# A change to a kernel

A Trainium2 kernel in Tile for eight cores. Each change is traced through the code before it is run; then its result is given, and at the end why.

## The inputs

From the reference program:

~~~python
D_MODEL = 1024
BATCH = 1
SEQ = 256
DEPTH = 2
N_MIXERS = 2
S5_GROUP = 16
S5_GROUPS = D_MODEL // S5_GROUP
S5_STATE = 64
HEAD_DIM = 64
N_HEADS = D_MODEL // HEAD_DIM
D_ATTN = N_HEADS * HEAD_DIM
DILATED_PAIRS = ((128, 1), (512, 4), (2048, 16))
N_DIL_GROUPS = len(DILATED_PAIRS)
ATTN_BLOCK = 128
N_BUCKETS = 32
MAX_DISTANCE = 2048
D_FF = ((8 * D_MODEL // 3 + 127) // 128) * 128
N_EXPERTS = 8
TOP_K = 2
D_FF_EXPERT = 7 * D_MODEL // 2
N_S5_LAYERS = (DEPTH + 1) // 2
N_ATTN_LAYERS = DEPTH // 2
DEEPNORM_ALPHA = (2 * DEPTH) ** 0.25
DEEPNORM_BETA = (8 * DEPTH) ** -0.25
LN_EPS = 1e-5
NEG_INF = -1e30
kernel_name = 'hybrid_s5_dilated_attn_moe_deepnorm'
~~~

The reference program's inputs, by name, type and shape, before any split over the cores:

~~~text
x: bfloat16 [1, 256, 1024]
s5_w_in: bfloat16 [1, 1024, 1024]
s5_a_re: bfloat16 [1, 64, 64]
s5_a_im: bfloat16 [1, 64, 64]
s5_log_dt: bfloat16 [1, 64]
s5_b_re: bfloat16 [1, 64, 64, 16]
s5_b_im: bfloat16 [1, 64, 64, 16]
s5_c_re: bfloat16 [1, 64, 16, 64]
s5_c_im: bfloat16 [1, 64, 16, 64]
s5_d: bfloat16 [1, 1024]
s5_w_glu: bfloat16 [1, 1024, 2048]
attn_w_qkv: bfloat16 [1, 1024, 9216]
attn_w_o: bfloat16 [1, 1024, 1024]
rel_bias: bfloat16 [32, 16]
ffn_w1: bfloat16 [1, 1024, 2816]
ffn_w3: bfloat16 [1, 1024, 2816]
ffn_w2: bfloat16 [1, 2816, 1024]
moe_w_router: bfloat16 [1, 1024, 8]
moe_w1: bfloat16 [1, 8, 1024, 3584]
moe_w3: bfloat16 [1, 8, 1024, 3584]
moe_w2: bfloat16 [1, 8, 3584, 1024]
ln_g: bfloat16 [2, 2, 1024]
ln_b: bfloat16 [2, 2, 1024]
~~~

## The kernel

This version passes the check below. Parts that the changes do not touch are left out, as marked.

~~~python
import math
import numpy as np
import ml_dtypes
import concourse.bass as bass
from concourse import mybir
bf = mybir.dt.bfloat16
f32 = mybir.dt.float32
i32 = mybir.dt.int32
DepSync = mybir.DependencyClass.Sync
DepReason = mybir.DependencyReason.DATA
DependencyInfo = mybir.DependencyInfo
ACT = mybir.ActivationFunctionType
ALU = mybir.AluOpType
AX = mybir.AxisListType
ALPHA = 4 ** 0.25
EPS = 1e-5
NEG = -1e30
DIL = (1, 4, 16)
def input_shard_spec():
    A = ("core_a", "core_b", "hbm")
    B = ("core_a", "core_b")
    return {
# ... lines 23 to 41 left out
def _bucket(d):
    d = np.maximum(d, 0)
    large = 16 + (np.log(np.maximum(d, 1) / 16) / math.log(2048 / 16) * 16).astype(np.int64)
    large = np.minimum(large, 31)
    return np.where(d < 16, d, large).astype(np.int32)
def _consts():
    p = np.arange(128)
    ident = np.eye(128)
    anti = np.eye(128)[::-1]
# ... lines 51 to 65 left out
def _onehot():
    m = np.arange(384)
    d = 255 - m
    oh = np.zeros((33, 3, 384))
    for g, dil in enumerate(DIL):
        ok = (d >= 0) & (d % dil == 0)
        if dil == 1:
            ok &= d <= 128
        b = _bucket(np.maximum(d, 0))
        oh[b[ok], g, m[ok]] = 1
        oh[32, g, ~ok] = NEG
    return oh.reshape(33, 1152).astype(ml_dtypes.bfloat16)
def kernel(tc, ins, outs):
    nc = tc.nc
    ET = mybir.EngineType
    G = [list(range(8))]
    V, SC, GP, PE = nc.vector, nc.scalar, nc.gpsimd, nc.tensor
    R1, R3, R2, RP, END = 0, 57344, 114688, 172032, 211456
    with tc.sbuf_pool(name="arena", bufs=1) as A, tc.psum_pool(name="ps", bufs=1) as PS, \
            tc.manual_schedule(engines={ET.SP, ET.PE, ET.Activation, ET.DVE}):
        off = {}
        class Region:
            def __init__(self, lo, hi):
                self.at, self.hi = lo, hi
            def __call__(self, shape, dt, name, n=1):
                off[name] = self.at
                size = (int(np.prod(shape[1:])) * (2 if dt == bf else 4) + 31) // 32 * 32
                out = []
                for i in range(n):
                    assert self.at + size <= self.hi, (name, self.at, size, self.hi)
                    out.append(A.tile(shape, dt, name="%s%d" % (name, i), offset=self.at))
                    self.at += size
                return out if n > 1 else out[0]
        def bank(name):
            return PS.tile([128, 512], f32, name=name, tag="a", bufs=3)
        def bbank(name):
            return PS.tile([128, 1024], bf, name=name, tag="a", bufs=3)
        def wide(name):
            return PS.tile([128, 1024], f32, name=name, tag="w", bufs=2)
        def exchange(dst, src, pat, kind):
            with tc.collective(replica_groups=G, shared_outs=[dst], sems=1) as cc:
                (r,) = cc.sems
                n = cc.remote_dma_broadcast_einops(dst, src, remote_sem=r, **{kind: pat})
                cc.wait_inc(r, n, acquire=[dst])
        def ag(dst, src):
            exchange(dst, src, "R p f -> S p R f", "repeat")
        def ag_rows(dst, src):
            exchange(dst, src, "R a b d -> S (R a) b d", "repeat")
        def a2a(dst, src):
            exchange(dst, src, "R p S c -> S p R c", "rearrange")
        chain = []
        def load(out, in_, depth=3):
            i = nc.sync.dma_start(out=out, in_=in_)
            if len(chain) >= depth:
                tc.add_manual_dep(i.ins, chain[-depth].ins.name, DependencyInfo(DepSync, DepReason))
            chain.append(i)
        def stt(out, a, s, b, op0=ALU.mult, op1=ALU.add):
            V.scalar_tensor_tensor(out, a, s, b, op0, op1)
        S1, S3, S2, SP_ = Region(R1, R3), Region(R3, R2), Region(R2, RP), Region(RP, END)
        pid_s = nc.sync.partition_id()
        pid_v = nc.vector.partition_id()
# ... lines 127 to 132 left out
        SC.dma_start(out=a4[:, 0], in_=ins["s5_a_re"][0].rearrange("(j g) p -> (g p) j", j=4))
# ... lines 134 to 139 left out
        GP.dma_start(out=cst[:, 0:488], in_=ctab[:, 0:488])
        ident, iota = cst[:, 0:128], cst[:, 128:384]
        mskb = cst[:, 384:416].rearrange("p (j g) -> p j g", j=4)
        mskc = cst[:, 416:424]
        low8 = cst[:, 424:488].rearrange("p (e f) -> p e f", e=8)
        cst2 = cst[:, 488:872]
        anti, tri, eyes = cst[:, 488:616], cst[:, 616:744], cst[:, 744:872]
# ... lines 147 to 150 left out
        for c, nm in enumerate(("re", "im")):
            nc.sync.dma_start(out=bri[:, c], in_=ins["s5_b_" + nm][0].rearrange("(j g) p c -> (g p) j c", j=4))
        nc.sync.dma_start(out=win[:], in_=ins["s5_w_in"][0].rearrange("(k p) c -> p k c", p=128))
        for c, nm in enumerate(("re", "im")):
            nc.sync.dma_start(out=cri[:, c], in_=ins["s5_c_" + nm][0].rearrange("g c p -> (g c) p"))
        nc.sync.dma_start(out=dsk[:], in_=ins["s5_d"][0].rearrange("(p o) -> p o", o=1))
        lnrow = S1([64, 128], bf, "lnrow")
        rb = S1([33, 2], bf, "rb")
        oh = S1([33, 1152], bf, "oh")
# ... lines 160 to 166 left out
        GP.dma_start(out=lnrow[0:32, :], in_=ins["ln_g"][:].rearrange("i j (k p) -> (i j k) p", p=128))
        GP.dma_start(out=lnrow[32:64, :], in_=ins["ln_b"][:].rearrange("i j (k p) -> (i j k) p", p=128))
        GP.dma_start(out=oh[:], in_=ohtab[:])
        GP.dma_start(out=rb[0:32, :], in_=ins["rel_bias"][:])
        GP.dma_start(out=cst2, in_=ctab[:, 488:872])
        GP.dma_start(out=wr[:], in_=ins["moe_w_router"][0].rearrange("(k p) e -> p k e", p=128))
        def warm(n):
            for _ in range(n):
                PE.matmul(scratch[:, 0:384], ident, cst[:, 0:384], start=True, stop=True)
        scratch = PS.tile([128, 512], f32, name="scratch", tag="d", bufs=1)
        MAGIC = 12582912.0
        T = lambda n: S1([128, 4], f32, n)
        lre, dt, trn, kk, fr, s2, cs, lrd = (T(n) for n in ("lre", "dt", "trn", "kk", "fr", "s2", "cs", "lrd"))
        abr, abi, den, t1, t2, t3, t4, qr, qi, sn1, sh1 = (T(n) for n in ("abr", "abi", "den", "t1", "t2", "t3", "t4", "qr", "qi", "sn1", "sh1"))
        mag = S3([128, 4], f32, "mag")
        lim = a4[:, 1]
        TB = S3([128, 4, 3, 256], bf, "TB")
# ... lines 184 to 186 left out
        uT = S3([128, 256], bf, "uT")
        BT = S3([128, 8, 128], bf, "BT")
        CT = S3([128, 4, 128], bf, "CT")
        CN = S3([128, 4, 128], bf, "CN")
        dd = S3([128, 128], bf, "dd")
        b1 = S1([128, 4, 16], f32, "b1", 4)
        bb = S1([128, 2, 4, 16], bf, "bb")
        bblk = S1([128, 2, 4, 8, 16], bf, "bblk")
        cblk = S1([128, 2, 8, 64], bf, "cblk")
        dskf = S1([128, 1], f32, "dskf")
        def table_ops(j):
            return [lambda: V.tensor_scalar(rt[j][:], iota, fr[:, j:j + 1], None, ALU.mult),
                    lambda: V.tensor_scalar(rk[j][:], rt[j][:], MAGIC, -MAGIC, ALU.add, ALU.add),
                    lambda: V.tensor_sub(rt[j][:], rt[j][:], rk[j][:])]
        def table_act(j):
            SC.activation(rk[j][:], rt[j][:], ACT.Abs)
            SC.activation(TB[:, j, 2], rt[j][:], ACT.Sin, scale=2 * math.pi)
            SC.activation(TB[:, j, 1], rk[j][:], ACT.Sin, scale=-2 * math.pi, bias=hpi[:])
            SC.activation(TB[:, j, 0], rt[j][:], ACT.Sin, scale=-2 * math.pi)
        def window(j):
            t = TB[:, j, 0]
            return bass.AP(tensor=t.tensor, offset=t.offset, ap=[list(t.ap[0]), [256, 2], [256, 2], [1, 256]])
        def xhalf(a):
            px = bbank("px")
            for k in range(8):
                PE.transpose(px[:, k * 128:(k + 1) * 128], xin[a][:, k * 128:(k + 1) * 128], ident)
            SC.copy(xT[:, :, a * 128:(a + 1) * 128], px[:].rearrange("p (k t) -> p k t", k=8))
# ... lines 214 to 226 left out
        to = [o for j in range(4) for o in table_ops(j)]
# ... lines 228 to 260 left out
        for c in range(2):
            (GP if c else V).tensor_mul(bblk[:, c], bb[:, c].unsqueeze(2).to_broadcast([128, 4, 8, 16]),
                                        mskb.unsqueeze(3).to_broadcast([128, 4, 8, 16]))
# ... lines 264 to 270 left out
        pu = wide("pu")
        for k in range(8):
            PE.matmul(pu[:, 0:256], win[:, k], xT[:, k], start=(k == 0), stop=(k == 7))
        SC.copy(uT[:], pu[:, 0:256])
        pt = bbank("pt_ln")
        PE.transpose(pt[:, 0:64], lnrow[:], ident[0:64, 0:64])
        lnf = SP_([128, 2, 4, 8], f32, "lnf")
        bv = S1([2, 1152], bf, "bv")
        pb = wide("pbias")
        pbs = (pb[0:2, 0:384], pb[0:2, 512:896], pu[0:2, 512:896])
        for g in range(3):
            PE.matmul(pbs[g], rb[:], oh[:, g * 384:(g + 1) * 384], start=True, stop=True)
        SC.copy(lnf[:].rearrange("p a b c -> p (a b c)"), pt[:, 0:64])
        for g in range(3):
            SC.copy(bv[:, g * 384:(g + 1) * 384], pbs[g])
        pb1 = bbank("pb1")
        for i in range(8):
            PE.transpose(pb1[:, i * 128:(i + 1) * 128], bblk[:, i // 4, i % 4].rearrange("p g c -> p (g c)"), ident)
        for c in range(2):
            V.tensor_copy(BT[:, c * 4:c * 4 + 4].rearrange("p a b -> p (a b)"), pb1[:, c * 512:(c + 1) * 512])
        table_act(1)
        py = wide("py")
        bu = S3([128, 2, 256], bf, "bu", 4)
        M = S3([128, 2, 2, 256], bf, "M", 2)
        g_ = S3([128, 2, 256], bf, "g_", 2)
        P_ = S3([128, 2, 2, 256], bf, "P_", 4)
        def bu_mm(j):
            pj = bank("pj")
            PE.matmul(pj[:, 0:256], BT[:, j], uT[:], start=True, stop=True)
            PE.matmul(pj[:, 256:512], BT[:, 4 + j], uT[:], start=True, stop=True)
            SC.copy(bu[j][:].rearrange("p a b -> p (a b)"), pj[:])
        pvs = {}
        def pre(j):
            V.tensor_mul(M[j % 2][:], window(j), bu[j][:].unsqueeze(1).to_broadcast([128, 2, 2, 256]))
            pvs[j] = bank("pv")
            for x_ in range(2):
                PE.matmul(pvs[j][:], ident, M[j % 2][:, :, x_], start=(x_ == 0), stop=(x_ == 1))
        def scan(j):
            mb_ = mag[:, j:j + 1].to_broadcast([128, 256])
            for o in range(2):
                V.tensor_tensor_scan(g_[j % 2][:, o], mb_, pvs[j][:, o * 256:(o + 1) * 256], 0.0, ALU.mult, ALU.add)
        def post(j):
            (V if j == 3 else GP).tensor_mul(P_[j][:], window(j), g_[j % 2][:].unsqueeze(1).to_broadcast([128, 2, 2, 256]))
        def cmm(j):
            for o, w_ in ((0, CT), (1, CN)):
                for x_ in range(2):
                    PE.matmul(py[:, 0:256], w_[:, j], P_[j][:, o, x_], start=False, stop=(j == 3 and o == 1 and x_ == 1))
        bu_mm(0)
        bu_mm(1)
        pre(0)
        pc1 = bbank("pc1")
        for i in range(8):
            PE.transpose(pc1[:, i * 128:(i + 1) * 128], cblk[:, i // 4, (i % 4) * 2:(i % 4) * 2 + 2].rearrange("p g c -> p (g c)"), ident)
        table_act(2)
        pre(1)
        SC.copy(CT[:].rearrange("p b c -> p (b c)"), pc1[:, 0:512])
        SC.activation(CN[:].rearrange("p b c -> p (b c)"), pc1[:, 512:1024], ACT.Copy, scale=-1.0)
        scan(0)
        post(0)
        PE.matmul(py[:, 0:256], dd[:], uT[:], start=True, stop=False)
        bu_mm(2)
        table_act(3)
        pre(2)
        scan(1)
        post(1)
        bu_mm(3)
        cmm(0)
        pre(3)
        scan(2)
        post(2)
        cmm(1)
        scan(3)
        post(3)
        cmm(2)
        cmm(3)
        SC.preload_act_table_set("gelu_apprx_tanh_and_others")
        gT = S3([128, 256], bf, "gT")
        SC.activation(gT[:], py[:, 0:256], ACT.Gelu_apprx_tanh)
        XT = SP_([128, 8, 256], bf, "XT", 2)
# ... lines 350 to 354 left out
        bscr = nc.dram_tensor("bscr", [2, 3, 384], bf)
        bm = SP_([128, 6, 256], bf, "bm")
# ... lines 357 to 360 left out
        qz = S2([128, 3, 2, 256], bf, "qz")
        kT = S2([128, 3, 256], bf, "kT")
        vz = S2([128, 2, 3, 2, 128], bf, "vz")
        pp = S2([128, 768], bf, "pp", 2)
        pT = S2([128, 6, 128], bf, "pT", 2)
        dg = S2([128, 128], bf, "dg", 2)
# ... lines 367 to 369 left out
        fw1 = F2([128, 8, 352], bf, "fw1")
        fw3 = F2([128, 8, 352], bf, "fw3")
        fw2 = F2([128, 3, 1024], bf, "fw2")
        hid = F2([128, 3, 256], bf, "hid")
        fsl = F2([128, 256], bf, "fsl")
        x2c = Region(R2 + 37376, RP)([128, 8, 256], bf, "x2c")
        load(fw1[:], ins["ffn_w1"][0].rearrange("(k p) f -> p k f", p=128))
        load(fw3[:], ins["ffn_w3"][0].rearrange("(k p) f -> p k f", p=128))
        load(fw2[:, 0:2], ins["ffn_w2"][0, 0:256].rearrange("(k p) f -> p k f", p=128))
        load(fw2[0:96, 2], ins["ffn_w2"][0, 256:352])
        wq = ins["attn_w_qkv"][0].rearrange("(k p) (i c) -> p k i c", p=128, i=9)
# ... lines 381 to 387 left out
        w2 = {}
        def load_w2s(which):
            for i in which:
                w2[i] = Region(R2 + i * 7168, RP)([128, 7, 512], bf, "w2_%d_" % i)
                load_w2(i, w2[i])
        def load_w(w_, nm):
            for e in range(2):
                for k in range(8):
                    load(w_[e][k][:], ins[nm][0, e, k * 128:(k + 1) * 128, :])
        def load_w2(i, w):
            h, e, q = i // 4, i // 2 % 2, i % 2
            v = ins["moe_w2"][0, e, :, h * 512:(h + 1) * 512].rearrange("(f p) d -> p f d", p=128)
            for f0, f1 in ((0, 4), (4, 7)):
                load(w[:, f0:f1], v[:, q * 7 + f0:q * 7 + f1])
        W1R = Region(R1, R3)
        w1 = [W1R([128, 1792], bf, "w1_%d_" % e, 8) for e in range(2)]
        load_w(w1, "moe_w1")
        vgs = S3([128, 8, 64], bf, "vgs")
# ... lines 406 to 412 left out
        th = S3([128, 4, 64], f32, "th")
        SC.activation(th[:], vgr[:, 4:8], ACT.Tanh, scale=0.5)
        SC.preload_act_table_set("natural_log_exp_and_others")
        sv = S3([128, 4, 64], f32, "sv")
# ... lines 417 to 422 left out
        ob = SP_([128, 8, 32], bf, "ob", 2)
# ... lines 424 to 430 left out
        def layer_norm(idx, o):
            SC.activation(zz[:, :, 32:64], z[:], ACT.Square)
            V.tensor_copy(zz[:, :, 0:32], z[:])
            pm = bank("pm")
            for k in range(8):
                PE.matmul(pm[:, 0:64], onesm[:], zz[:, k], start=(k == 0), stop=(k == 7))
            SC.activation(rs[:, 0], pm[:, 0:32], ACT.Square)
            V.tensor_sub(zc[:], z[:], pm[:, 0:32].unsqueeze(1).to_broadcast([128, 8, 32]))
            stt(rs[:, 1], pm[:, 32:64], EPS, rs[:, 0], ALU.add, ALU.subtract)
            SC.activation(rs[:, 2], rs[:, 1], ACT.Ln, bias=epsv[:])
            SC.activation(rs[:, 2], rs[:, 2], ACT.Exp, scale=-0.5)
            V.tensor_mul(zc[:], zc[:], lnf[:, 0, idx].unsqueeze(2).to_broadcast([128, 8, 32]))
            V.tensor_mul(zc[:], zc[:], rs[:, 2].unsqueeze(1).to_broadcast([128, 8, 32]))
            V.tensor_add(o[:], zc[:], lnf[:, 1, idx].unsqueeze(2).to_broadcast([128, 8, 32]))
            if idx < 3:
                GP.tensor_add(res[:], zc[:], lnf[:, 1, idx].unsqueeze(2).to_broadcast([128, 8, 32]))
        flat = lambda t: t[:].rearrange("p k t -> p (k t)")
        layer_norm(0, ob[0])
# ... lines 449 to 451 left out
        def kslice(t, k):
            return t[:, :, k * 32:(k + 1) * 32]
        RED = SP_.at
        part = SP_([128, 8, 8, 32], bf, "part")
        got = SP_([128, 8, 256], bf, "got")
        def reduce_to_owner(mk, res):
            for kp in range(4):
                pk = bank("pk")
                for i in range(2):
                    mk(kp * 2 + i, pk[:, i * 256:(i + 1) * 256])
                (V.tensor_copy if kp % 2 else SC.copy)(
                    part[:, :, kp * 2:kp * 2 + 2, :], pk[:].rearrange("p (k s t) -> p s k t", k=2, s=8))
            a2a(got[:], part[:].rearrange("p s k t -> p s (k t)"))
            pr = bank("pr")
            for s in range(8):
                PE.matmul(pr[:, 0:256], ident, got[:, s], start=(s == 0), stop=(s == 7))
            stt(flat(z), flat(res), ALPHA, pr[:, 0:256])
# ... lines 469 to 477 left out
        def ffn2(k, o):
            for f in range(3):
                n = 128 if f < 2 else 96
                PE.matmul(o, fw2[0:n, f, k * 128:(k + 1) * 128], hid[0:n, f], start=(f == 0), stop=(f == 2))
        reduce_to_owner(ffn2, res)
        layer_norm(1, ob[1])
        x2T = XT[0]
        ag(x2T[:], flat(ob[1]))
        GP.memset(qz[:], 0.0)
# ... lines 487 to 496 left out
        for a in range(2):
            pvv = bank("pvv")
# ... lines 499 to 502 left out
            SC.copy(vz[:, a, :, 1, 64:128], pv4[:, :, 1])
        load_w2s((6, 7, 5))
        mx = SP_([128, 4], f32, "mx")
        sm = SP_([128, 4], f32, "sm")
        units = [(qt, h) for qt in (1, 0) for h in range(2)]
        psc = {}
        def scores(u):
            qt, h = units[u]
            nk = 128 * (qt + 1)
            psc[u] = wide("psc")
            for g in range(3):
                o = psc[u][:, g * nk:(g + 1) * nk]
                PE.matmul(o, qz[:, g, h, qt * 128:(qt + 1) * 128], kT[:, g, 0:nk], start=True, stop=False)
                PE.matmul(o, anti, bm[:, h * 3 + g, 256 - nk:256], start=False, stop=True)
        def soft(u):
            qt, h = units[u]
            nk = 128 * (qt + 1)
            V.tensor_reduce(mx[:, u:u + 1], psc[u][:, 0:3 * nk], AX.X, ALU.max, negate=True)
            SC.activation(pp[u % 2][:, 0:3 * nk], psc[u][:, 0:3 * nk], ACT.Exp, bias=mx[:, u:u + 1], accum_out=sm[:, u:u + 1])
            V.reciprocal(sm[:, u:u + 1], sm[:, u:u + 1])
            V.tensor_scalar(dg[u % 2][:], ident, sm[:, u:u + 1], None, ALU.mult)
        po = bank("po")
        def attend(u):
            qt, h = units[u]
            nb = 3 * (qt + 1)
            for b0 in range(0, nb, 3):
                ptp = bank("ptp")
                for b in range(3):
                    PE.matmul(ptp[:, b * 128:(b + 1) * 128], pp[u % 2][:, (b0 + b) * 128:(b0 + b + 1) * 128], dg[u % 2][:], start=True, stop=True)
                (V.tensor_copy if b0 else SC.copy)(pT[u % 2][:, b0:b0 + 3].rearrange("p a b -> p (a b)"), ptp[:, 0:384])
            for b in range(nb):
                g, kt = b // (qt + 1), b % (qt + 1)
                PE.matmul(po[:, qt * 128:(qt + 1) * 128], vz[:, kt, g, h], pT[u % 2][:, b], start=(h == 0 and b == 0), stop=(h == 1 and b == nb - 1))
        scores(0)
        scores(1)
        soft(0)
        for u in range(4):
            if u + 1 < 4:
                soft(u + 1)
            attend(u)
            if u + 2 < 4:
                scores(u + 2)
        V.tensor_copy(oT[:], po[:, 0:256])
        def wo_mm(k, o):
            PE.matmul(o, wo[:, k * 128:(k + 1) * 128], oT[:], start=True, stop=True)
# ... lines 548 to 556 left out
        lg = SP_([16, 2, 8], f32, "lg")
        t8 = SP_([16, 2, 8], f32, "t8")
        cmp_ = SP_([16, 2, 8, 8], f32, "cmp_")
        eq_ = SP_([16, 2, 8, 8], f32, "eq_")
# ... lines 561 to 569 left out
        for b in range(2):
            oth = lg[:, b].unsqueeze(1).to_broadcast([16, 8, 8])
            own = lg[:, b].unsqueeze(2).to_broadcast([16, 8, 8])
            V.tensor_tensor(cmp_[:, b], oth, own, ALU.is_gt)
            V.tensor_tensor(eq_[:, b], oth, own, ALU.is_equal)
            V.tensor_mul(eq_[:, b], eq_[:, b], low8[0:16])
# ... lines 576 to 578 left out
        gs = SP_([16, 2, 8], f32, "gs")
        stt(gs[:], gl[:], 1.0, rk8[:], ALU.add, ALU.mult)
        MP = Region(RED, SP_.hi)
        xg = MP([128, 8, 2, 256], bf, "xg")
        assert MP.at <= SP_.at
        gAll = SP_([128, 2, 8], f32, "gAll")
        ag_rows(gAll[:], gs[:])
        xt3 = Region(off["XT"], off["XT"] + 4096)([16, 2, 1024], bf, "xt3")
# ... lines 587 to 591 left out
        x3 = SP_([128, 2, 1024], bf, "x3")
        print("SP", SP_.at, END)
        ag_rows(x3[:], xt3[:])
# ... lines 595 to 597 left out
        XR = Region(off["XT"], off["XT"] + 8192)
        act0 = XR([128, 14, 256], bf, "act0")
        act1 = Region(R1, R3)([128, 14, 256], bf, "act1")
        eye = SP_([128, 2, 8], f32, "eye")
        V.tensor_copy(eye[:].rearrange("p a b -> p (a b)"), eyes[:, bass.ds(pid_v * 16, 16)])
# ... lines 603 to 611 left out
        ppos = wide("ppos")
# ... lines 613 to 617 left out
        cnt = SP_([1, 8], i32, "cnt")
        cf = SP_([1, 2], f32, "cf")
# ... lines 620 to 622 left out
        S = Region(off["bm"], off["bm"] + 3072)([128, 2, 2, 256], bf, "S")
# ... lines 624 to 627 left out
        V.tensor_scalar(cf[:], ppos[0:1, 4:6], 128.5, None, ALU.is_gt)
        V.tensor_scalar(cnt[:, 2:4], cf[:], 127.0, 1.0, ALU.mult, ALU.add)
        V.tensor_scalar(cnt[:, 4:6], cf[:], 255.0, 1.0, ALU.mult, ALU.add)
        def shapes(eng, lo, top):
            out = []
            for i in range(2):
                n = eng.value_load(cnt[0:1, lo + i:lo + i + 1], min_val=1, max_val=top)
                r = eng.shape_register(3 + lo + i)
                eng.move_shape([r], [[(1, n)]])
                out.append(r)
            return out
        pn = shapes(PE, 0, 256)
        an = shapes(SC, 0, 256)
        vn = shapes(V, 0, 256)
        def dyn(ap, r):
            return ap.shape_from_register(r)
        for k in range(8):
            p_ = wide("pgx")
            for e in range(2):
                for b in range(2):
                    PE.matmul(dyn(p_[:, e * 256:(e + 1) * 256], pn[e]), x3[:, b, k * 128:(k + 1) * 128], dyn(S[:, b, e], pn[e]), start=(b == 0), stop=(b == 1))
            SC.activation(dyn(xg[:, k, 0], an[0]), dyn(p_[:, 0:256], an[0]), ACT.Copy)
            V.tensor_copy(dyn(xg[:, k, 1], vn[1]), dyn(p_[:, 256:512], vn[1]))
# ... lines 651 to 653 left out
        sl = Region(off["z"], off["z"] + 2048)([128, 256], f32, "sl", 2)
        for i in range(2):
            GP.memset(sl[i][:], 0.0)
        acts = (act0, act1)
        it = 0
        sgT = SP_([128, 2, 2, 256], bf, "sgT")
        for e in range(2):
            for f in range(14):
                p_ = mp[it % 3]
                for c, w_ in enumerate((w1, w3)):
                    for k in range(8):
                        PE.matmul(dyn(p_[:, c * 256:(c + 1) * 256], pn[e]), w_[e][k][:, f * 128:(f + 1) * 128], dyn(xg[:, k, e], pn[e]), start=(k == 0), stop=(k == 7))
                SC.activation(dyn(sl[it % 2][:], an[e]), dyn(p_[:, 0:256], an[e]), ACT.Silu)
                V.tensor_mul(acts[e][:, f], sl[it % 2][:], p_[:, 256:512])
                it += 1
                if it == 4:
                    pst = PS.tile([128, 2, 2, 2, 128], bf, name="pst", tag="w", bufs=2)
# ... lines 671 to 678 left out
        Y = Region(R1 + 7168, R1 + 28672)
# ... lines 680 to 687 left out
        pcn, ptn = shapes(PE, 2, 128), shapes(PE, 4, 256)
        acn, vcn = shapes(SC, 2, 128), shapes(V, 2, 128)
        pys = {}
        def y_mm(kb):
            h, c = kb // 4, kb % 4
            pys[kb] = bank("pyb")
            for e in range(2):
                for f in range(14):
                    PE.matmul(dyn(pys[kb][:, e * 256:(e + 1) * 256], pn[e]), w2[h * 4 + e * 2 + f // 7][:, f % 7, c * 128:(c + 1) * 128], dyn(acts[e][:, f], pn[e]), start=(f == 0), stop=(f == 13))
            y = yT[kb % 2]
            SC.activation(dyn(y[:, 0], an[0]), dyn(pys[kb][:, 0:256], an[0]), ACT.Copy)
            V.tensor_copy(dyn(y[:, 1], vn[1]), dyn(pys[kb][:, 256:512], vn[1]))
        def y_out(kb):
            h, c = kb // 4, kb % 4
            y, s_ = yT[kb % 2], ys[kb % 2]
            p_ = wide("pyt")
            pt_ = p_[:, 0:512].rearrange("p (e c d) -> p e c d", e=2, c=2)
            for e in range(2):
                PE.matmul(pt_[:, e, 0], y[:, e, 0:128], ident, start=True, stop=True)
                PE.matmul(dyn(pt_[:, e, 1], pcn[e]), y[:, e, 128:256], dyn(ident, pcn[e]), start=True, stop=True)
            V.tensor_copy(s_[:, :, 0], pt_[:, :, 0])
            SC.activation(dyn(s_[:, 0, 1], acn[0]), dyn(pt_[:, 0, 1], acn[0]), ACT.Copy)
            SC.activation(dyn(s_[:, 1, 1], acn[1]), dyn(pt_[:, 1, 1], acn[1]), ACT.Copy)
        def y_comb(kb):
            h, c = kb // 4, kb % 4
            s_ = ys[kb % 2]
            pc = bank("pc2")
            PE.matmul(pc[:, 0:256], s_[:, 0, 0], sgT[:, 0, 0], start=True, stop=False)
            for e in range(2):
                PE.matmul(dyn(pc[:, 0:256], ptn[e]), s_[:, e, 1], dyn(sgT[:, e, 1], ptn[e]), start=False, stop=False)
            PE.matmul(pc[:, 0:256], s_[:, 1, 0], sgT[:, 1, 0], start=False, stop=True)
            (SC.copy if kb % 2 else V.tensor_copy)(partm[h][:, :, c, :], pc[:, 0:256].rearrange("p (s t) -> p s t", s=8))
# ... lines 720 to 746 left out
~~~

## The check

Each version is built for the chip and then run in the instruction-level simulator with its race detector on. The run must end, and the outputs must be finite and agree with the reference within bounds. A version can fail by a data race, a semaphore race, a deadlock, NaN or inf, wrong values, a read of memory that it has not written, or a refusal by the build. The simulator fills memory that was never written with NaN and refuses most reads of bytes that still belong to an earlier tile. Tile gives a tile its slot at its first write; tiles of one tag take their slots in the order in which the code first writes them, while other ready work may be reordered; a deadlock over slots is found when the kernel is built.

## Change 1, to the kernel above

~~~diff
--- before.py
+++ after.py
@@ -114,7 +114,7 @@
         def a2a(dst, src):
             exchange(dst, src, "R p S c -> S p R c", "rearrange")
         chain = []
-        def load(out, in_, depth=3):
+        def load(out, in_, depth=4):
             i = nc.sync.dma_start(out=out, in_=in_)
             if len(chain) >= depth:
                 tc.add_manual_dep(i.ins, chain[-depth].ins.name, DependencyInfo(DepSync, DepReason))
@@ -171,9 +171,9 @@
         GP.dma_start(out=cst2, in_=ctab[:, 488:872])
         GP.dma_start(out=wr[:], in_=ins["moe_w_router"][0].rearrange("(k p) e -> p k e", p=128))
         def warm(n):
+            scratch = PS.tile([128, 512], f32, name="scratch", tag="d", bufs=1)
             for _ in range(n):
                 PE.matmul(scratch[:, 0:384], ident, cst[:, 0:384], start=True, stop=True)
-        scratch = PS.tile([128, 512], f32, name="scratch", tag="d", bufs=1)
         MAGIC = 12582912.0
         T = lambda n: S1([128, 4], f32, n)
         lre, dt, trn, kk, fr, s2, cs, lrd = (T(n) for n in ("lre", "dt", "trn", "kk", "fr", "s2", "cs", "lrd"))
@@ -259,8 +259,9 @@
             if i in (0, 1, 2, 3, 4):
                 to[4 + i]()
         for c in range(2):
-            (GP if c else V).tensor_mul(bblk[:, c], bb[:, c].unsqueeze(2).to_broadcast([128, 4, 8, 16]),
-                                        mskb.unsqueeze(3).to_broadcast([128, 4, 8, 16]))
+            for eng, j0 in ((V, 0), (GP, 2)):
+                eng.tensor_mul(bblk[:, c, j0:j0 + 2], bb[:, c, j0:j0 + 2].unsqueeze(2).to_broadcast([128, 2, 8, 16]),
+                               mskb[:, j0:j0 + 2].unsqueeze(3).to_broadcast([128, 2, 8, 16]))
         for o in to[9:]:
             o()
         V.tensor_copy(dskf[:], dsk[:])
@@ -272,32 +273,21 @@
         for k in range(8):
             PE.matmul(pu[:, 0:256], win[:, k], xT[:, k], start=(k == 0), stop=(k == 7))
         SC.copy(uT[:], pu[:, 0:256])
-        pt = bbank("pt_ln")
-        PE.transpose(pt[:, 0:64], lnrow[:], ident[0:64, 0:64])
-        lnf = SP_([128, 2, 4, 8], f32, "lnf")
-        bv = S1([2, 1152], bf, "bv")
-        pb = wide("pbias")
-        pbs = (pb[0:2, 0:384], pb[0:2, 512:896], pu[0:2, 512:896])
-        for g in range(3):
-            PE.matmul(pbs[g], rb[:], oh[:, g * 384:(g + 1) * 384], start=True, stop=True)
-        SC.copy(lnf[:].rearrange("p a b c -> p (a b c)"), pt[:, 0:64])
-        for g in range(3):
-            SC.copy(bv[:, g * 384:(g + 1) * 384], pbs[g])
+        table_act(1)
         pb1 = bbank("pb1")
         for i in range(8):
-            PE.transpose(pb1[:, i * 128:(i + 1) * 128], bblk[:, i // 4, i % 4].rearrange("p g c -> p (g c)"), ident)
+            PE.transpose(pb1[:, i * 128:(i + 1) * 128], bblk[:, i % 2, i // 2].rearrange("p g c -> p (g c)"), ident)
         for c in range(2):
             V.tensor_copy(BT[:, c * 4:c * 4 + 4].rearrange("p a b -> p (a b)"), pb1[:, c * 512:(c + 1) * 512])
-        table_act(1)
         py = wide("py")
         bu = S3([128, 2, 256], bf, "bu", 4)
         M = S3([128, 2, 2, 256], bf, "M", 2)
-        g_ = S3([128, 2, 256], bf, "g_", 2)
+        g_ = S3([128, 2, 256], bf, "g_", 4)
         P_ = S3([128, 2, 2, 256], bf, "P_", 4)
         def bu_mm(j):
             pj = bank("pj")
-            PE.matmul(pj[:, 0:256], BT[:, j], uT[:], start=True, stop=True)
-            PE.matmul(pj[:, 256:512], BT[:, 4 + j], uT[:], start=True, stop=True)
+            PE.matmul(pj[:, 0:256], BT[:, 2 * j], uT[:], start=True, stop=True)
+            PE.matmul(pj[:, 256:512], BT[:, 2 * j + 1], uT[:], start=True, stop=True)
             SC.copy(bu[j][:].rearrange("p a b -> p (a b)"), pj[:])
         pvs = {}
         def pre(j):
@@ -308,9 +298,9 @@
         def scan(j):
             mb_ = mag[:, j:j + 1].to_broadcast([128, 256])
             for o in range(2):
-                V.tensor_tensor_scan(g_[j % 2][:, o], mb_, pvs[j][:, o * 256:(o + 1) * 256], 0.0, ALU.mult, ALU.add)
+                V.tensor_tensor_scan(g_[j][:, o], mb_, pvs[j][:, o * 256:(o + 1) * 256], 0.0, ALU.mult, ALU.add)
         def post(j):
-            (V if j == 3 else GP).tensor_mul(P_[j][:], window(j), g_[j % 2][:].unsqueeze(1).to_broadcast([128, 2, 2, 256]))
+            (V if j >= 2 else GP).tensor_mul(P_[j][:], window(j), g_[j][:].unsqueeze(1).to_broadcast([128, 2, 2, 256]))
         def cmm(j):
             for o, w_ in ((0, CT), (1, CN)):
                 for x_ in range(2):
@@ -318,32 +308,43 @@
         bu_mm(0)
         bu_mm(1)
         pre(0)
+        table_act(2)
+        bu_mm(2)
+        pre(1)
+        scan(0)
+        post(0)
+        bu_mm(3)
+        table_act(3)
+        scan(1)
+        post(1)
+        pre(2)
+        pre(3)
         pc1 = bbank("pc1")
         for i in range(8):
             PE.transpose(pc1[:, i * 128:(i + 1) * 128], cblk[:, i // 4, (i % 4) * 2:(i % 4) * 2 + 2].rearrange("p g c -> p (g c)"), ident)
-        table_act(2)
-        pre(1)
         SC.copy(CT[:].rearrange("p b c -> p (b c)"), pc1[:, 0:512])
         SC.activation(CN[:].rearrange("p b c -> p (b c)"), pc1[:, 512:1024], ACT.Copy, scale=-1.0)
-        scan(0)
-        post(0)
+        SC.preload_act_table_set("gelu_apprx_tanh_and_others")
         PE.matmul(py[:, 0:256], dd[:], uT[:], start=True, stop=False)
-        bu_mm(2)
-        table_act(3)
-        pre(2)
-        scan(1)
-        post(1)
-        bu_mm(3)
-        cmm(0)
-        pre(3)
         scan(2)
         post(2)
+        cmm(0)
         cmm(1)
         scan(3)
         post(3)
+        pt = bbank("pt_ln")
+        PE.transpose(pt[:, 0:64], lnrow[:], ident[0:64, 0:64])
+        lnf = SP_([128, 2, 4, 8], f32, "lnf")
+        bv = S1([2, 1152], bf, "bv")
+        pb = wide("pbias")
+        pbs = (pb[0:2, 0:384], pb[0:2, 512:896], bank("pbc")[0:2, 0:384])
+        for g in range(3):
+            PE.matmul(pbs[g], rb[:], oh[:, g * 384:(g + 1) * 384], start=True, stop=True)
+        SC.copy(lnf[:].rearrange("p a b c -> p (a b c)"), pt[:, 0:64])
+        for g in range(3):
+            SC.copy(bv[:, g * 384:(g + 1) * 384], pbs[g])
         cmm(2)
         cmm(3)
-        SC.preload_act_table_set("gelu_apprx_tanh_and_others")
         gT = S3([128, 256], bf, "gT")
         SC.activation(gT[:], py[:, 0:256], ACT.Gelu_apprx_tanh)
         XT = SP_([128, 8, 256], bf, "XT", 2)
@@ -373,8 +374,10 @@
         hid = F2([128, 3, 256], bf, "hid")
         fsl = F2([128, 256], bf, "fsl")
         x2c = Region(R2 + 37376, RP)([128, 8, 256], bf, "x2c")
-        load(fw1[:], ins["ffn_w1"][0].rearrange("(k p) f -> p k f", p=128))
-        load(fw3[:], ins["ffn_w3"][0].rearrange("(k p) f -> p k f", p=128))
+        for k in (0, 4):
+            load(fw1[:, k:k + 4], ins["ffn_w1"][0, k * 128:(k + 4) * 128].rearrange("(k p) f -> p k f", p=128))
+        for k in (0, 4):
+            load(fw3[:, k:k + 4], ins["ffn_w3"][0, k * 128:(k + 4) * 128].rearrange("(k p) f -> p k f", p=128))
         load(fw2[:, 0:2], ins["ffn_w2"][0, 0:256].rearrange("(k p) f -> p k f", p=128))
         load(fw2[0:96, 2], ins["ffn_w2"][0, 256:352])
         wq = ins["attn_w_qkv"][0].rearrange("(k p) (i c) -> p k i c", p=128, i=9)
@@ -393,15 +396,17 @@
         def load_w(w_, nm):
             for e in range(2):
                 for k in range(8):
-                    load(w_[e][k][:], ins[nm][0, e, k * 128:(k + 1) * 128, :])
+                    for c in range(2):
+                        load(w_[e][k][:, c * 896:(c + 1) * 896], ins[nm][0, e, k * 128:(k + 1) * 128, c * 896:(c + 1) * 896])
         def load_w2(i, w):
             h, e, q = i // 4, i // 2 % 2, i % 2
             v = ins["moe_w2"][0, e, :, h * 512:(h + 1) * 512].rearrange("(f p) d -> p f d", p=128)
-            for f0, f1 in ((0, 4), (4, 7)):
+            for f0, f1 in ((0, 2), (2, 4), (4, 6), (6, 7)):
                 load(w[:, f0:f1], v[:, q * 7 + f0:q * 7 + f1])
         W1R = Region(R1, R3)
         w1 = [W1R([128, 1792], bf, "w1_%d_" % e, 8) for e in range(2)]
         load_w(w1, "moe_w1")
+        warm(10)
         vgs = S3([128, 8, 64], bf, "vgs")
         for i in range(2):
             pg = bank("pg")
@@ -410,6 +415,7 @@
             (V.tensor_copy if i else SC.copy)(vgs[:, :, i * 32:(i + 1) * 32], pg[:, 0:256].rearrange("p (s t) -> p s t", s=8))
         vgr = S3([128, 8, 64], bf, "vgr")
         a2a(vgr[:], vgs[:])
+        warm(20)
         th = S3([128, 4, 64], f32, "th")
         SC.activation(th[:], vgr[:, 4:8], ACT.Tanh, scale=0.5)
         SC.preload_act_table_set("natural_log_exp_and_others")
@@ -428,12 +434,13 @@
         w3 = [W3R([128, 1792], bf, "w3_%d_" % e, 8) for e in range(2)]
         load_w(w3, "moe_w3")
         res = SP_([128, 8, 32], f32, "res")
-        def layer_norm(idx, o):
+        def layer_norm(idx, o, wn=0):
             SC.activation(zz[:, :, 32:64], z[:], ACT.Square)
             V.tensor_copy(zz[:, :, 0:32], z[:])
             pm = bank("pm")
             for k in range(8):
                 PE.matmul(pm[:, 0:64], onesm[:], zz[:, k], start=(k == 0), stop=(k == 7))
+            warm(wn)
             SC.activation(rs[:, 0], pm[:, 0:32], ACT.Square)
             V.tensor_sub(zc[:], z[:], pm[:, 0:32].unsqueeze(1).to_broadcast([128, 8, 32]))
             stt(rs[:, 1], pm[:, 32:64], EPS, rs[:, 0], ALU.add, ALU.subtract)
@@ -445,7 +452,7 @@
             if idx < 3:
                 GP.tensor_add(res[:], zc[:], lnf[:, 1, idx].unsqueeze(2).to_broadcast([128, 8, 32]))
         flat = lambda t: t[:].rearrange("p k t -> p (k t)")
-        layer_norm(0, ob[0])
+        layer_norm(0, ob[0], 30)
         x1T = XT[1]
         ag(x1T[:], flat(ob[0]))
         SC.preload_act_table_set("silu_and_others")
@@ -462,6 +469,7 @@
                 (V.tensor_copy if kp % 2 else SC.copy)(
                     part[:, :, kp * 2:kp * 2 + 2, :], pk[:].rearrange("p (k s t) -> p s k t", k=2, s=8))
             a2a(got[:], part[:].rearrange("p s k t -> p s (k t)"))
+            warm(14)
             pr = bank("pr")
             for s in range(8):
                 PE.matmul(pr[:, 0:256], ident, got[:, s], start=(s == 0), stop=(s == 7))
@@ -480,9 +488,11 @@
                 n = 128 if f < 2 else 96
                 PE.matmul(o, fw2[0:n, f, k * 128:(k + 1) * 128], hid[0:n, f], start=(f == 0), stop=(f == 2))
         reduce_to_owner(ffn2, res)
-        layer_norm(1, ob[1])
+        layer_norm(1, ob[1], 30)
         x2T = XT[0]
         ag(x2T[:], flat(ob[1]))
+        eye = SP_([128, 2, 8], f32, "eye")
+        V.tensor_copy(eye[:].rearrange("p a b -> p (a b)"), eyes[:, bass.ds(pid_v * 16, 16)])
         GP.memset(qz[:], 0.0)
         GP.memset(vz[:], 0.0)
         V.tensor_copy(x2c[:].rearrange("p k (r t) -> p r k t", r=8), x2T[:].rearrange("p r (k t) -> p r k t", k=8))
@@ -494,54 +504,54 @@
             SC.activation(qz[0:64, g, 0], pq[0:64, 0:256], ACT.Copy, scale=0.125)
             SC.activation(qz[64:128, g, 1], pq[64:128, 0:256], ACT.Copy, scale=0.125)
             V.tensor_copy(kT[:, g], pq[:, 256:512])
+        pp = pp + Region(R2 + 41472, R2 + 43008)([128, 384], bf, "ppb", 2)
+        mx = SP_([128, 4], f32, "mx")
+        sm = SP_([128, 4], f32, "sm")
+        units = [(1, 0), (1, 1), (0, 0), (0, 1)]
+        psc = {}
+        for u, (qt, h) in enumerate(units):
+            nk = 128 * (qt + 1)
+            psc[u] = wide("psc") if qt else bank("psc")
+            for g in range(3):
+                o = psc[u][:, g * nk:(g + 1) * nk]
+                PE.matmul(o, qz[:, g, h, qt * 128:(qt + 1) * 128], kT[:, g, 0:nk], start=True, stop=False)
+                PE.matmul(o, anti, bm[:, h * 3 + g, 256 - nk:256], start=False, stop=True)
+            V.tensor_reduce(mx[:, u:u + 1], psc[u][:, 0:3 * nk], AX.X, ALU.max, negate=True)
+            SC.activation(pp[u][:, 0:3 * nk], psc[u][:, 0:3 * nk], ACT.Exp, bias=mx[:, u:u + 1], accum_out=sm[:, u:u + 1])
         for a in range(2):
-            pvv = bank("pvv")
+            pvv = PS.tile([128, 512], f32, name="pvv", tag="d", bufs=1) if a == 0 else bank("pvv")
             for k in range(8):
                 PE.matmul(pvv[:, 0:384], x2c[:, k, a * 128:(a + 1) * 128], wqkv[:, k, 2::3, :], start=(k == 0), stop=(k == 7))
             pv4 = pvv[:, 0:384].rearrange("p (g h c) -> p g h c", g=3, h=2)
             V.tensor_copy(vz[:, a, :, 0, 0:64], pv4[:, :, 0])
-            SC.copy(vz[:, a, :, 1, 64:128], pv4[:, :, 1])
+            V.tensor_copy(vz[:, a, :, 1, 64:128], pv4[:, :, 1])
         load_w2s((6, 7, 5))
-        mx = SP_([128, 4], f32, "mx")
-        sm = SP_([128, 4], f32, "sm")
-        units = [(qt, h) for qt in (1, 0) for h in range(2)]
-        psc = {}
-        def scores(u):
+        po = PS.tile([128, 512], f32, name="po", tag="d", bufs=1)
+        def attend(u):
             qt, h = units[u]
             nk = 128 * (qt + 1)
-            psc[u] = wide("psc")
-            for g in range(3):
-                o = psc[u][:, g * nk:(g + 1) * nk]
-                PE.matmul(o, qz[:, g, h, qt * 128:(qt + 1) * 128], kT[:, g, 0:nk], start=True, stop=False)
-                PE.matmul(o, anti, bm[:, h * 3 + g, 256 - nk:256], start=False, stop=True)
-        def soft(u):
-            qt, h = units[u]
-            nk = 128 * (qt + 1)
-            V.tensor_reduce(mx[:, u:u + 1], psc[u][:, 0:3 * nk], AX.X, ALU.max, negate=True)
-            SC.activation(pp[u % 2][:, 0:3 * nk], psc[u][:, 0:3 * nk], ACT.Exp, bias=mx[:, u:u + 1], accum_out=sm[:, u:u + 1])
+            nb = 3 * (qt + 1)
             V.reciprocal(sm[:, u:u + 1], sm[:, u:u + 1])
             V.tensor_scalar(dg[u % 2][:], ident, sm[:, u:u + 1], None, ALU.mult)
-        po = bank("po")
-        def attend(u):
-            qt, h = units[u]
-            nb = 3 * (qt + 1)
             for b0 in range(0, nb, 3):
                 ptp = bank("ptp")
                 for b in range(3):
-                    PE.matmul(ptp[:, b * 128:(b + 1) * 128], pp[u % 2][:, (b0 + b) * 128:(b0 + b + 1) * 128], dg[u % 2][:], start=True, stop=True)
+                    PE.matmul(ptp[:, b * 128:(b + 1) * 128], pp[u][:, (b0 + b) * 128:(b0 + b + 1) * 128], dg[u % 2][:], start=True, stop=True)
                 (V.tensor_copy if b0 else SC.copy)(pT[u % 2][:, b0:b0 + 3].rearrange("p a b -> p (a b)"), ptp[:, 0:384])
+        def pv(u):
+            qt, h = units[u]
+            nb = 3 * (qt + 1)
             for b in range(nb):
                 g, kt = b // (qt + 1), b % (qt + 1)
                 PE.matmul(po[:, qt * 128:(qt + 1) * 128], vz[:, kt, g, h], pT[u % 2][:, b], start=(h == 0 and b == 0), stop=(h == 1 and b == nb - 1))
-        scores(0)
-        scores(1)
-        soft(0)
-        for u in range(4):
-            if u + 1 < 4:
-                soft(u + 1)
-            attend(u)
-            if u + 2 < 4:
-                scores(u + 2)
+        attend(0)
+        attend(1)
+        pv(0)
+        attend(2)
+        pv(1)
+        attend(3)
+        pv(2)
+        pv(3)
         V.tensor_copy(oT[:], po[:, 0:256])
         def wo_mm(k, o):
             PE.matmul(o, wo[:, k * 128:(k + 1) * 128], oT[:], start=True, stop=True)
@@ -567,22 +577,20 @@
         V.tensor_add(s12[:], t8[:, :, 0], t8[:, :, 1])
         stt(gl[:], lg[:], 2.0, s12[:].unsqueeze(2).to_broadcast([16, 2, 8]), ALU.mult, ALU.subtract)
         SC.activation(gl[:], gl[:], ACT.Tanh, scale=0.5)
-        for b in range(2):
-            oth = lg[:, b].unsqueeze(1).to_broadcast([16, 8, 8])
-            own = lg[:, b].unsqueeze(2).to_broadcast([16, 8, 8])
-            V.tensor_tensor(cmp_[:, b], oth, own, ALU.is_gt)
-            V.tensor_tensor(eq_[:, b], oth, own, ALU.is_equal)
-            V.tensor_mul(eq_[:, b], eq_[:, b], low8[0:16])
+        oth = lg[:].unsqueeze(2).to_broadcast([16, 2, 8, 8])
+        own = lg[:].unsqueeze(3).to_broadcast([16, 2, 8, 8])
+        V.tensor_tensor(eq_[:], oth, own, ALU.is_equal)
+        V.tensor_tensor(cmp_[:], oth, own, ALU.is_gt)
+        V.tensor_mul(eq_[:], eq_[:], low8[0:16].unsqueeze(1).to_broadcast([16, 2, 8, 8]))
         V.tensor_add(cmp_[:], cmp_[:], eq_[:])
         V.tensor_reduce(rk8[:], cmp_[:], AX.X, ALU.add)
         V.tensor_scalar(rk8[:], rk8[:], 1.5, 0.5, ALU.is_lt, ALU.mult)
         gs = SP_([16, 2, 8], f32, "gs")
         stt(gs[:], gl[:], 1.0, rk8[:], ALU.add, ALU.mult)
         MP = Region(RED, SP_.hi)
-        xg = MP([128, 8, 2, 256], bf, "xg")
+        xg = MP([128, 2, 8, 256], bf, "xg")
         assert MP.at <= SP_.at
         gAll = SP_([128, 2, 8], f32, "gAll")
-        ag_rows(gAll[:], gs[:])
         xt3 = Region(off["XT"], off["XT"] + 4096)([16, 2, 1024], bf, "xt3")
         for b in range(2):
             px = bbank("px3")
@@ -591,15 +599,19 @@
             (V.tensor_copy if b else SC.copy)(xt3[:, b], px[0:16])
         x3 = SP_([128, 2, 1024], bf, "x3")
         print("SP", SP_.at, END)
-        ag_rows(x3[:], xt3[:])
+        with tc.collective(replica_groups=G, shared_outs=[gAll[:], x3[:]], sems=2) as cc:
+            rows = "R a b d -> S (R a) b d"
+            n0 = cc.remote_dma_broadcast_einops(gAll[:], gs[:], remote_sem=cc.sems[0], repeat=rows)
+            n1 = cc.remote_dma_broadcast_einops(x3[:], xt3[:], remote_sem=cc.sems[1], repeat=rows)
+            cc.wait_inc(cc.sems[0], n0, acquire=[gAll[:]])
+            cc.wait_inc(cc.sems[1], n1, acquire=[x3[:]])
+        warm(20)
         mp = [bank("mp%d" % i) for i in range(3)]
         for i in range(3):
             V.memset(mp[i][:], 0.0)
         XR = Region(off["XT"], off["XT"] + 8192)
         act0 = XR([128, 14, 256], bf, "act0")
         act1 = Region(R1, R3)([128, 14, 256], bf, "act1")
-        eye = SP_([128, 2, 8], f32, "eye")
-        V.tensor_copy(eye[:].rearrange("p a b -> p (a b)"), eyes[:, bass.ds(pid_v * 16, 16)])
         gm = SP_([128, 2, 2, 8], f32, "gm")
         gt = SP_([128, 2, 2], f32, "gt")
         for b in range(2):
@@ -616,7 +628,6 @@
         PE.matmul(ppos[:, 2:4], tri, selb[:, 1], start=True, stop=False)
         PE.matmul(ppos[:, 2:4], onesb[:], selb[:, 0], start=False, stop=True)
         cnt = SP_([1, 8], i32, "cnt")
-        cf = SP_([1, 2], f32, "cf")
         V.tensor_scalar(cnt[:, 0:2], ppos[0:1, 4:6], 1.0, None, ALU.max)
         pos = SP_([128, 2, 2], f32, "pos")
         V.tensor_copy(pos[:].rearrange("p a b -> p (a b)"), ppos[:, 0:4])
@@ -625,29 +636,34 @@
         for e in range(2):
             for b in range(2):
                 V.tensor_scalar(S[:, b, e], iota, pos[:, b, e:e + 1], sel[:, b, e:e + 1], ALU.is_equal, ALU.mult)
-        V.tensor_scalar(cf[:], ppos[0:1, 4:6], 128.5, None, ALU.is_gt)
-        V.tensor_scalar(cnt[:, 2:4], cf[:], 127.0, 1.0, ALU.mult, ALU.add)
-        V.tensor_scalar(cnt[:, 4:6], cf[:], 255.0, 1.0, ALU.mult, ALU.add)
-        def shapes(eng, lo, top):
+        def shapes(eng):
             out = []
             for i in range(2):
-                n = eng.value_load(cnt[0:1, lo + i:lo + i + 1], min_val=1, max_val=top)
-                r = eng.shape_register(3 + lo + i)
-                eng.move_shape([r], [[(1, n)]])
-                out.append(r)
+                n = eng.value_load(cnt[0:1, i:i + 1], min_val=1, max_val=256)
+                big = (n - 1) // 128
+                rows = []
+                for j, shape in enumerate(([(1, n)], [(1, n), (256, 4)], [(1, big * 127 + 1)], [(1, big * 255 + 1)])):
+                    r = eng.shape_register(3 + 4 * i + j)
+                    eng.move_shape([r], [shape])
+                    rows.append(r)
+                out.append(rows)
             return out
-        pn = shapes(PE, 0, 256)
-        an = shapes(SC, 0, 256)
-        vn = shapes(V, 0, 256)
+        pn, an, vn = shapes(PE), shapes(SC), shapes(V)
         def dyn(ap, r):
             return ap.shape_from_register(r)
-        for k in range(8):
-            p_ = wide("pgx")
-            for e in range(2):
-                for b in range(2):
-                    PE.matmul(dyn(p_[:, e * 256:(e + 1) * 256], pn[e]), x3[:, b, k * 128:(k + 1) * 128], dyn(S[:, b, e], pn[e]), start=(b == 0), stop=(b == 1))
-            SC.activation(dyn(xg[:, k, 0], an[0]), dyn(p_[:, 0:256], an[0]), ACT.Copy)
-            V.tensor_copy(dyn(xg[:, k, 1], vn[1]), dyn(p_[:, 256:512], vn[1]))
+        for e in range(2):
+            for kh in range(2):
+                p_ = wide("pgx")
+                for k4 in range(4):
+                    k = kh * 4 + k4
+                    for b in range(2):
+                        PE.matmul(dyn(p_[:, k4 * 256:(k4 + 1) * 256], pn[e][0]), x3[:, b, k * 128:(k + 1) * 128], dyn(S[:, b, e], pn[e][0]), start=(b == 0), stop=(b == 1))
+                dst = xg[:, e, kh * 4:kh * 4 + 4]
+                src = p_[:].rearrange("p (k n) -> p k n", k=4)
+                if kh:
+                    V.tensor_copy(dyn(dst, vn[e][1]), dyn(src, vn[e][1]))
+                else:
+                    SC.activation(dyn(dst, an[e][1]), dyn(src, an[e][1]), ACT.Copy)
         for e in range(2):
             for b in range(2):
                 V.tensor_scalar(Sg[:, b, e], iota, pos[:, b, e:e + 1], gt[:, b, e:e + 1], ALU.is_equal, ALU.mult)
@@ -662,8 +678,8 @@
                 p_ = mp[it % 3]
                 for c, w_ in enumerate((w1, w3)):
                     for k in range(8):
-                        PE.matmul(dyn(p_[:, c * 256:(c + 1) * 256], pn[e]), w_[e][k][:, f * 128:(f + 1) * 128], dyn(xg[:, k, e], pn[e]), start=(k == 0), stop=(k == 7))
-                SC.activation(dyn(sl[it % 2][:], an[e]), dyn(p_[:, 0:256], an[e]), ACT.Silu)
+                        PE.matmul(dyn(p_[:, c * 256:(c + 1) * 256], pn[e][0]), w_[e][k][:, f * 128:(f + 1) * 128], dyn(xg[:, e, k], pn[e][0]), start=(k == 0), stop=(k == 7))
+                SC.activation(dyn(sl[it % 2][:], an[e][0]), dyn(p_[:, 0:256], an[e][0]), ACT.Silu)
                 V.tensor_mul(acts[e][:, f], sl[it % 2][:], p_[:, 256:512])
                 it += 1
                 if it == 4:
@@ -685,18 +701,16 @@
         fo = Region(R3, R3 + 28672)([32, 8, 1024], bf, "fo")
         for t in yT + ys:
             GP.memset(t[:], 0.0)
-        pcn, ptn = shapes(PE, 2, 128), shapes(PE, 4, 256)
-        acn, vcn = shapes(SC, 2, 128), shapes(V, 2, 128)
         pys = {}
         def y_mm(kb):
             h, c = kb // 4, kb % 4
             pys[kb] = bank("pyb")
             for e in range(2):
                 for f in range(14):
-                    PE.matmul(dyn(pys[kb][:, e * 256:(e + 1) * 256], pn[e]), w2[h * 4 + e * 2 + f // 7][:, f % 7, c * 128:(c + 1) * 128], dyn(acts[e][:, f], pn[e]), start=(f == 0), stop=(f == 13))
+                    PE.matmul(dyn(pys[kb][:, e * 256:(e + 1) * 256], pn[e][0]), w2[h * 4 + e * 2 + f // 7][:, f % 7, c * 128:(c + 1) * 128], dyn(acts[e][:, f], pn[e][0]), start=(f == 0), stop=(f == 13))
             y = yT[kb % 2]
-            SC.activation(dyn(y[:, 0], an[0]), dyn(pys[kb][:, 0:256], an[0]), ACT.Copy)
-            V.tensor_copy(dyn(y[:, 1], vn[1]), dyn(pys[kb][:, 256:512], vn[1]))
+            SC.activation(dyn(y[:, 0], an[0][0]), dyn(pys[kb][:, 0:256], an[0][0]), ACT.Copy)
+            V.tensor_copy(dyn(y[:, 1], vn[1][0]), dyn(pys[kb][:, 256:512], vn[1][0]))
         def y_out(kb):
             h, c = kb // 4, kb % 4
             y, s_ = yT[kb % 2], ys[kb % 2]
@@ -704,17 +718,17 @@
             pt_ = p_[:, 0:512].rearrange("p (e c d) -> p e c d", e=2, c=2)
             for e in range(2):
                 PE.matmul(pt_[:, e, 0], y[:, e, 0:128], ident, start=True, stop=True)
-                PE.matmul(dyn(pt_[:, e, 1], pcn[e]), y[:, e, 128:256], dyn(ident, pcn[e]), start=True, stop=True)
+                PE.matmul(dyn(pt_[:, e, 1], pn[e][2]), y[:, e, 128:256], dyn(ident, pn[e][2]), start=True, stop=True)
             V.tensor_copy(s_[:, :, 0], pt_[:, :, 0])
-            SC.activation(dyn(s_[:, 0, 1], acn[0]), dyn(pt_[:, 0, 1], acn[0]), ACT.Copy)
-            SC.activation(dyn(s_[:, 1, 1], acn[1]), dyn(pt_[:, 1, 1], acn[1]), ACT.Copy)
+            SC.activation(dyn(s_[:, 0, 1], an[0][2]), dyn(pt_[:, 0, 1], an[0][2]), ACT.Copy)
+            SC.activation(dyn(s_[:, 1, 1], an[1][2]), dyn(pt_[:, 1, 1], an[1][2]), ACT.Copy)
         def y_comb(kb):
             h, c = kb // 4, kb % 4
             s_ = ys[kb % 2]
             pc = bank("pc2")
             PE.matmul(pc[:, 0:256], s_[:, 0, 0], sgT[:, 0, 0], start=True, stop=False)
             for e in range(2):
-                PE.matmul(dyn(pc[:, 0:256], ptn[e]), s_[:, e, 1], dyn(sgT[:, e, 1], ptn[e]), start=False, stop=False)
+                PE.matmul(dyn(pc[:, 0:256], pn[e][3]), s_[:, e, 1], dyn(sgT[:, e, 1], pn[e][3]), start=False, stop=False)
             PE.matmul(pc[:, 0:256], s_[:, 1, 0], sgT[:, 1, 0], start=False, stop=True)
             (SC.copy if kb % 2 else V.tensor_copy)(partm[h][:, :, c, :], pc[:, 0:256].rearrange("p (s t) -> p s t", s=8))
         pr = None
~~~

### Trace

1. Hunks in order, no verdict.
- `load(..., depth=4)`: the manual dependency moves from `chain[-3]` to `chain[-4]`.
- `scratch`: now a fresh tag-`d` tile (1 buffer) per `warm` call.
- `bblk`: split over V (j 0-1) and GP (j 2-3) for each c.
- S5 section: `pb1` is permuted, `g_` gets 4 buffers, `post(2)` goes to V, `pre`/`scan`/`table_act`/`pc1` are reordered, and the `pt_ln`/`pbias` block moves later with a new `bank("pbc")`.
- Loads of `fw1`, `fw3`, `w1`, `w3`, `w2` are cut smaller.
- `warm` calls are added, and `layer_norm` takes `wn`.
- `eye` moves earlier in `SP_`.
- Attention: scores and exp for all four units come first; `ppb` is placed at R2+41472; `pvv` (a=0) and `po` use tag `d`; `attend` is split from `pv`.
- Router compare runs over both b at once. Two gathers become one collective with two semaphores.
- `shapes` builds four registers per expert. `xg` becomes [128,2,8,256], copied four k at a time.

2. PSUM total: `a` 3 x 2 KiB, `w` 2 x 4 KiB, `d` 1 x 2 KiB make 8 banks, unchanged.

3. Tag `a` in the S5 section, in first-write order: pb1, pj0, pj1, pv0, pj2, pv1, pj3, pv2, pv3, pc1, pt_ln, pbc. Can three slots block?
- pv0 takes pb1's slot after the two BT copies. pj2 takes pj0's after the bu0 copy. pv1 takes pj1's after the bu1 copy.
- pj3 needs pv0 or pj2 freed: `scan(0)`, or the bu2 copy on SC. On V, `scan(0)` follows only M0 and M1, and M1 needs bu1 and `table_act(1)`, both earlier.
- pv2 and pv3 find slots through bu2/bu3 copies and `scan(1)`, which V runs before the M2 multiply.
- pc1 is written while pv2 and pv3 are held, so it needs pj3's slot. The bu3 copy on SC precedes `table_act(3)` and the CT copy.
Nothing in this chain waits on a later PE instruction.

4. Tag `w`: pu, then py (first write is the `dd` matmul), then pbias. pu's only printed reader is now the uT copy, since `pbs[2]` left it. pbias therefore reuses pu's slot while py is live. The Skill's PSUM page says a start clears the whole bank's bits; does a start fall in py's bank between `dd` and `cmm(3)`? The intervening starts go to pt_ln, pbias and pbc, which are other tiles in other banks. The accumulation survives.

5. Index pairing: `bblk[:, i % 2, i // 2]` puts c=0 of j at slot 2j and c=1 at 2j+1. `bu_mm` reads `BT[:, 2*j]` and `BT[:, 2*j+1]`. For j=0: 0,1; j=2: 4,5; j=3: 6,7. Same values as before. The split operands are all [128,2,8,16], and GP touches SBUF only.

6. Reuse: `M[j % 2]` is rewritten by `pre(2)` after pv0's matmuls and by `pre(3)` after pv1's. `g_[j]` is private per j. `post(0)` and `post(1)` may run late on GP, but `cmm(0)` and `cmm(1)` wait on P_[0] and P_[1]. `cmm(0)` also needs CT and CN, copied earlier on SC. `table_act(2)` and `table_act(3)` precede `pre(2)` and `pre(3)`. The gelu preload comes after the last Sin; only copies lie between.

7. Space: `g_` adds 2048 bytes to `S3` (57344). Some allocations are hidden, so the total cannot be formed; printed tiles leave several KiB. `eye` moves 64 bytes within `SP_`, and `cf` disappears. `xg` is 2*8*256*2 = 8192 bytes, exactly `part` plus `got` at RED, so it does not reach `eye`.

8. Tag `d`: scratch tiles have no reader, and PE alone writes them. pvv0 follows the LN1 `warm(30)`. `po` is first written in `pv(0)`, after V's two vz copies release pvv0; V runs those before any `attend` work. The next scratch, in `reduce_to_owner` for wo, waits for `V.tensor_copy(oT[:], po...)`, which `wo_mm` needs anyway. With `wn=0` the tile is made and never written, so by the rule that slots are given at first write it takes none. Whether the builder objects to an untouched tile is not shown.

9. Attention slots: psc0 and psc1 fill `w`; psc2, psc3 and pvv1 fill `a`. The first ptp waits for the exp of unit 2 on SC, which depends only on scores and `mx`. dg[0] is rewritten by `attend(2)` after `attend(0)`'s matmuls. pT[0] is rewritten after `pv(0)`, and pT[1] in `attend(3)` after `pv(1)`. In `po`, units 0 and 1 open and close columns 128-255 before unit 2's start. Partial sums are intact.

10. `ppb`: 2 x 768 bytes from 41472 end at 43008. x2c ends at 37376+4096 = 41472, so they touch without overlap. `w2_5` covers 35840 to 43008, including `ppb`. Its load is coded before `attend(2)` and `attend(3)` read `ppb`. Does the load overwrite live probabilities, or deadlock? A tile's release depends on all its accessors, so the first `w2_5` write waits for `attend(3)`'s matmuls. The SP queue stalls there; do the remaining attends need anything behind it? They read pp, dg, ident, vz and pT, all produced on SC, V, GP or by early loads. SP resumes. What the hidden `F2` and wqkv lines place at 41472 is unseen; that the passing code loads `w2_5` right after pvv suggests attention leaves it free.

11. Router: operands have three free dims, [16,2,8,8], as the passing `window` multiplies do. `unsqueeze(2)` varies the last axis as other and `unsqueeze(3)` as own; low8 repeats over b. The mapping matches the removed loop.

12. Collective: gs and xt3 are both written before it. Each broadcast has its own semaphore and its own count, n0 or n1, and each wait acquires its own output. No increment of one can satisfy the other. x3 and gAll are read after their acquires.

13. Shape registers: `big = (n - 1) // 128` gives 0 for n=1..128 and 1 for 129..256, so counts are 1 or 128 and 1 or 256, equal to the removed `cf` formulas. Register indices reach 10 instead of 8; no printed limit decides this. In `[(1, n), (256, 4)]`, source and destination both step 256 elements per k, so either dimension order visits matching elements. Columns past n are neither copied nor read through `dyn`. The source spans two banks; the Skill's advanced-details page allows one instruction to read multiple banks. Each 256-column group finishes both b before the next start in its bank, so finished data stays.

14. Loads: w1 halves cover 0-895 and 896-1791; w2 pieces cover f 0-1, 2-3, 4-5 and 6; fw1 and fw3 halves cover k 0-3 and 4-7. All bytes are written. Depth 4 loosens throttling only; data dependencies remain.

15. Weighing: no fault follows from the printed lines. The riskiest new access is `w2_5`'s load over `ppb`, closed by `ppb`'s release after `attend(3)` and by nothing in attention needing a later SP instruction. Residual doubts are the register indices to 10, the unwritten scratch with `wn=0`, and hidden placements. The forecast is that the version passes.

Verdict before the run: it passes the check (chance of passing: 75 in 100).

### Result

The version passed the check.

## Why change 1 passed

A near version deadlocked:

~~~text
concourse.bass_interp.DeadlockException: Deadlock detected!
Tile pbias_384 (needed by I-385, InstMatmult from kernel.py::342) is waiting for a slot of tag 'w' of pool 'ps' (bufs=2); all of that tag's slots are held by pu_267, py_292.
If the tiles on a line above must be live at the same time, raise bufs= for their tag or give some of them another tag.
Core 0, ins I-386, InstMatmult from kernel.py::342 deadlocked waiting for instruction I-385, InstMatmult from kernel.py::342 to start in instruction I-386
Core 0, ins I-387, InstMatmult from kernel.py::342 deadlocked waiting for instruction I-386, InstMatmult from kernel.py::342 to start in instruction I-387
[cut]
~~~

From that version to this one:

~~~diff
--- before.py
+++ after.py
@@ -338,5 +338,5 @@
         bv = S1([2, 1152], bf, "bv")
         pb = wide("pbias")
-        pbs = (pb[0:2, 0:384], pb[0:2, 512:896], pu[0:2, 512:896])
+        pbs = (pb[0:2, 0:384], pb[0:2, 512:896], bank("pbc")[0:2, 0:384])
         for g in range(3):
             PE.matmul(pbs[g], rb[:], oh[:, g * 384:(g + 1) * 384], start=True, stop=True)
~~~

Tag `w` has `bufs=2`, and at the moved bias block `pu` and `py` hold both slots. `py` opened with the `dd` matmul and must live until the gelu reads it, after `cmm(3)`. The first `pbias` matmul can therefore start only once `pu` is released, and a tile is released after all its accessors.

Here the third bias product (two rows of 384) goes to `bank("pbc")[0:2, 0:384]`, so the last printed access to `pu` is `SC.copy(uT[:], pu[:, 0:256])`, long done. `pbc` takes a slot of tag `a`, which earlier scans and copies free.

In the near version that product was `pu[0:2, 512:896]`. The third matmul, and the copy reading it, still used `pu`, yet they come behind the `pbias` matmul I-385, which needs `pu`'s slot. The message says this: `pbias_384` waits, the slots held by `pu_267, py_292`; I-386 waits for I-385 and I-387 for I-386. I-387 is likely the `pu` write.

The kernel before the change also used `pu` there. It was protected because `pbias` was written before `py`'s first write, so `pu` and `pbias` filled the tag and `py` waited.

Of the deciding rule, the first half, a slot at first write, is stated under the check; the second half, a slot held until the last access, is what the message shows for `pu`. The simulator pass says nothing of the chip: not run.

The trace in hindsight. The forecast was right. Step 4 decided it: "pu's only printed reader is now the uT copy", so `pbias` takes that slot while `py` lives. 

Step 15 calls the `w2_5` load the riskiest access; the near run shows the `w` slots were the tighter place. Step 3 lists `pt_ln` and `pbc` without closing their slots; scans and the pc1 copies free them.

The pass settles for the checker register index 10 (3+4+3), a scratch tile of `warm(0)`, and the hidden placements near 41472 to 43008. Steps 7 and 10 rested on left-out lines, and step 10 inferred free space from the older load order.

To carry over. When a block that borrows part of an older PSUM tile is moved behind another long-lived tile of the same tag, list the tiles holding slots at its first write and check that one has no access left that waits for that write, on the same queue or another.
